# A change to a kernel

A Trainium2 kernel in raw Bass. Each change is traced through the code before it is run; then its result is given, and at the end why.

## The inputs

From the reference program:

~~~python
D_MODEL = 1024
BATCH = 1
SEQ = 256
DEPTH = 1
GRID_W = 64
CTX_LEN = 256
D_CONV = D_MODEL // 2
CONV_K = 3
D_SSM = D_MODEL // 2
SSM_GROUP = 16
N_GROUPS = D_SSM // SSM_GROUP
STATE = 64
N_DIR = 2
D_FF = -(-8 * D_MODEL // (3 * 256)) * 256
D_IN_PROJ = 3 * D_CONV + D_SSM + 2 * D_MODEL
SPLITS = [D_CONV, 2 * D_CONV, 3 * D_CONV, 3 * D_CONV + D_SSM, 3 * D_CONV + D_SSM + D_MODEL]
U_LO, U_HI = 3 * D_CONV, 3 * D_CONV + D_SSM
RMS_EPS = 1e-6
DT_MIN, DT_MAX = 1e-3, 1e-1
kernel_name = "hybrid_shortconv_s5_adaln_prefix_block"
~~~

The reference program's inputs, by name, type and shape:

~~~text
x: float32 [1, 256, 1024]
c: float32 [1, 1024]
ctx: float32 [1, 256, 1024]
c_ctx: float32 [1024]
w_mod: float32 [1, 1024, 6144]
b_mod: float32 [1, 6144]
norm1_g: float32 [1, 1024]
norm2_g: float32 [1, 1024]
w_in: float32 [1, 1024, 4096]
b_in: float32 [1, 4096]
conv_w: float32 [1, 3, 512]
w_out_a: float32 [1, 512, 1024]
lam_re: float32 [1, 2, 32, 64]
lam_im: float32 [1, 2, 32, 64]
log_dt: float32 [1, 2, 32]
b_re: float32 [1, 2, 32, 64, 16]
b_im: float32 [1, 2, 32, 64, 16]
c_re: float32 [1, 2, 32, 16, 64]
c_im: float32 [1, 2, 32, 16, 64]
d_skip: float32 [1, 512]
w_glu: float32 [1, 512, 2048]
b_glu: float32 [1, 2048]
w_o: float32 [1, 1024, 1024]
w_ff_in: float32 [1, 1024, 5632]
w_ff_out: float32 [1, 2816, 1024]
final_g: float32 [1024]
~~~

## The kernel

This version passes the check below. Parts that the changes do not touch are left out, as marked.

~~~python
from contextlib import ExitStack
import concourse.bass as bass
from concourse import mybir
ACT = mybir.ActivationFunctionType
ALU = mybir.AluOpType
F32 = mybir.dt.float32
F32R = mybir.dt.float32r
P = 128
D = 1024
KD = D // P
NT = 256
DC = D // 2
KC = DC // P
DFF = 2816
KF = DFF // P
GRID_W = 64
H = 16
NG = DC // H
NS = 64
DG = 2 * NG
CH = 8
NC = NT // CH
EPS = 1e-6
PI = 3.141592653589793
# ... lines 25 to 28 left out
V_BMOD, V_BIN, V_BGLU, V_N1, V_N2, V_FG, V_CONV = 0, 48, 76, 92, 100, 108, 116
C_GB, C_GC, C_XIN, C_U, C_GA, C_GATEB = 0, DC, 2 * DC, 3 * DC, 4 * DC, 4 * DC + D
N_RAW = 3
UNIT = 2048
HALF = UNIT // 2
N_PIECE = 4
def build(nc, t, out, ctx):
    base = -(-nc.sbuf_base // 64) * 64
# ... lines 37 to 51 stand in the diff
    xT = at("xT", 72, [P, KD, NT])
    xtok2 = at("xtok2", 80, [P, 2, D])
# ... lines 54 to 56 left out
    sq_junk = at("sq_junk", 106, [P, D])
    v_rows = at("v_rows", 104, [2 * NC, NG, CH, H])
    X = at("X", 104, [P, DG, 2 * NC])
    p_rev = at("p_rev", 116, [P, NG, NC])
# ... lines 61 to 67 stand in the diff
    h2_lo = at("h2_lo", 144, [P, KD, NT], F32R)
    piece = at("piece", 152, [P, N_PIECE, D])
    par_b = at("par_b", 168, [P, 2, DG, H])
    par_c = at("par_c", 176, [P, 2, DG, H])
    ya = at("ya", 168, [P, KD, NT])
    sgb = at("sgb", 176, [P, KD, NT])
# ... lines 74 to 80 left out
    s_hi = at("s_hi", 184, [P, KC, NT], F32R)
# ... lines 82 to 86 left out
    s32 = at("s32", 197, [P, KC, NT])
# ... lines 88 to 92 left out
    gv = at("gv", 201, [P, 2, NT])
    cv = at("cv", 203, [P, 2, NT])
    y_rows = at("y_rows", 201, [P, CH, 8, H])
    sg = at("sg", 201, [P, 2, NT])
    end = [205.0]
    def small(name, cols, rows=P):
# ... lines 99 to 105 stand in the diff
    d_diag = at("d_diag", 196.5, [H, 8, H])
    assert end[0] <= 207.7, end[0]
    bank = [ctx.enter_context(nc.psum_tensor(f"bank{i}", [P, 512], F32)) for i in range(8)]
    r_dram = nc.dram_tensor("r_scratch", (NG, H, 240), F32, kind="Internal").ap()
    def sem(name):
        return ctx.enter_context(nc.semaphore(name))
    rows_in_s, lam_s, par_c_s, par_b_s, x_s, ctx_s, pack_s, xtok2_s, out_s, r_out_s, toep_s = (sem(n) for n in (
        "rows_loaded", "lam_loaded", "par_c_loaded", "par_b_loaded", "x_loaded", "ctx_loaded", "packs_loaded",
        "xtok2_loaded", "out_stored", "r_rows_stored", "toep_loaded"))
    raw_full = [sem(f"raw_full{i}") for i in range(N_RAW)]
# ... lines 116 to 122 stand in the diff
        "raw_used mm_done evac_act evac_dve ya_scaled y_mm y_evac s_T s_gelu s_hi_done s_ready "
        "hi_done lo_done sg_ready mrg_ready mul_done m_hi_done m_ready xT_mm xT_evac "
# ... lines 125 to 135 left out
    n_native = len(units)
# ... lines 137 to 141 left out
    split0 = 2 * (n_pre - n_native)
    split1 = split0 + 4
    ffn_slot = [(n_pre + j) % N_RAW for j in range(3)]
    loads, raw_count = [0] * N_RAW, []
    for q, (_, parts) in enumerate(units):
# ... lines 147 to 160 stand in the diff
    def bias_of(col):
        c = V_BIN + (col // P if col < C_U else col // P - KC)
# ... lines 163 to 168 stand in the diff
    def unit_used(q):
        if q < U0_GC:
            return S["u_mm"], q + 1
        if q < U0_OA:
            return S["mm_done"], 2 * (q - U0_GC) + 2
# ... lines 174 to 178 left out
    def _(sp):
        sp.dma_start(crow_in[:, :], t["c_rows"]).then_inc(rows_in_s, 16)
        sp.dma_start(rows_in[:, :], t["vec_rows"]).then_inc(rows_in_s, 16)
# ... lines 182 to 188 stand in the diff
            if old >= 0 and old < n_native:
                sp.wait_ge(*unit_used(old))
            elif old >= 0:
                sp.wait_ge(S["lo_done"], 2 * (old - n_native) + 2)
            for c0, n, src in parts:
                sp.dma_start(kview(raw[:, slot, :], k)[:, :, c0:c0 + n], src).then_inc(raw_full[slot], 16)
        for n in range(16):
            if n >= N_PIECE:
                sp.wait_ge(S["piece_used_pe"], n - N_PIECE + 1)
# ... lines 198 to 203 stand in the diff
            if n == 11:
                load_unit(0)
        for q in range(1, n_pre):
            load_unit(q)
            if q == U0_OA:
                sp.wait_ge(r_out_s, 16 * 4)
                for j in range(CH):
                    sp.dma_start(toep[H * j:H * j + H, :, :],
                                 r_dram[:, :, (CH - 1 - j) * H:(CH - 1 - j) * H + CH * H].rearrange("g h n -> h g n")
                                 ).then_inc(toep_s, 16)
            if q == U0_GLU + 2:
                sp.wait_ge(S["y_mm"], 1)
                sp.dma_start(xtok2[:, :, :], t["x"].rearrange("(a p) d -> p a d", p=P)).then_inc(xtok2_s, 16)
        def load_ffn(j, turn):
            slot = ffn_slot[j]
            if j < 2:
                src = w_fi[:, bass.ds(turn * 256 + j * DFF, 256)].rearrange("(k p) n -> p k n", p=P)
                sp.dma_start(kview(raw[:, slot, :], KD), src).then_inc(raw_full[slot], 16)
            else:
                src = w_fo[bass.ds(turn * 256, 256), :].rearrange("(k p) n -> p k n", p=P)
# ... lines 224 to 236 left out
        for tt in range(2):
            sp.wait_ge(S["fin_act"], tt + 1)
            sp.wait_ge(S["fin_dve"], tt + 1)
            sp.dma_start(out[tt * P:(tt + 1) * P, :], fin[:, tt, :]).then_inc(out_s, 16)
        sp.wait_ge(out_s, 32)
    @block.gpsimd
    def _(pool):
        g = nc.gpsimd
        g.memset(ident[:, :], 0.0).then_inc(S["zeroed"], 1)
# ... lines 246 to 252 stand in the diff
        def mod_piece(m):
            n, k, c = 16 + m, m // 4, m % 4
            if m < N_PIECE:
                pool.wait_ge(S["piece_used_pe"], n - N_PIECE + 1)
            else:
                pool.wait_ge(S["piece_used_dve"], m - N_PIECE + 1)
# ... lines 259 to 264 left out
            g.tensor_tensor(ya[:, f, :], ya[:, f, :], gv[:, f % 2, :], ALU.mult).then_inc(S["ya_scaled"], 1)
# ... lines 266 to 268 left out
        for f in range(KD):
            pool.wait_ge(*evac_count(T_GLU + 4 * (f // 2) + 2 + f % 2))
            if f >= 2:
                pool.wait_ge(S["m_ready"], f - 1)
            g.tensor_tensor(mrg[:, f % 2, :], yb[:, f % 2, :], sgb[:, f, :], ALU.mult).then_inc(S["mul_done"], 1)
            pool.wait_ge(S["mul_done"], f + 1)
# ... lines 275 to 281 stand in the diff
    @block.scalar
    def _(act):
        A, copy = nc.scalar.activation, nc.scalar.copy
        act.wait_ge(lam_s, 16)
        A(sm[:, DT, :], sm[:, LD, :], ACT.Exp).then_inc(S["dt_ready"], 1)
        act.wait_ge(S["lamdt_ready"], 1)
# ... lines 288 to 296 left out
        for tt in range(4):
# ... lines 298 to 301 left out
            A(sq_junk[:, :], xtok[:, tt, :], ACT.Square, accum_out=ssum[:, tt:tt + 1]).then_inc(S["sums_done"], 1)
        act.wait_ge(S["sums_done"], 4)
        A(srow[:, :], ssum[:, :], ACT.Sqrt, bias=epsc[:, 0:1], scale=1.0 / D).then_inc(S["sqrt_done"], 1)
        for k in range(KD):
            act.wait_ge(S["xn_mm"], k + 1)
# ... lines 307 to 317 stand in the diff
                    copy(dst[:, :, 16:128], src[:, :, 0:112])
                    copy(dst[:, :, 0:16], src[:, :, 112:128]).then_inc(S["h_evac"], 1)
# ... lines 320 to 335 stand in the diff
                for jj in range(2):
# ... lines 337 to 342 stand in the diff
                act.wait_ge(S["x_mm"], n - 3)
            copy(b_T[:, n % 4, :], bank[5 + n % 2][:, :]).then_inc(S["b_Tevac"], 1)
        def x_evac(n):
            act.wait_ge(S["x_mm"], n + 1)
            copy(X[:, 4 * n:4 * n + 4, :], bank[(4, 7)[n % 2]][:, 0:256].rearrange("p (g c) -> p g c", g=4)
# ... lines 348 to 355 left out
        def tile_bank(tile):
            act.wait_ge(S["mm_done"], tile + 1)
            return bank[tile % 4][:, 0:NT]
        for tile in range(T_OA):
            if 2 <= tile <= 10:
                ssm_pair(tile - 2)
            if evac_by[tile] == "act":
# ... lines 363 to 365 left out
                A(gv[:, f, :], tile_bank(tile), ACT.Identity, bias=bias_of(C_GC + 256 * q + P * f)).then_inc(S["evac_act"], 1)
        act.wait_ge(S["b_ready"], 16)
# ... lines 368 to 381 stand in the diff
                slot, k, need = q % N_RAW, units[q][0], raw_count[q]
            else:
# ... lines 384 to 413 stand in the diff
            copy(m_hi[:, f, :], mrg[:, f % 2, :]).then_inc(S["m_hi_done"], 1)
        for q in range(4):
            for f in range(2):
                if q:
                    act.wait_ge(*evac_count(T_GLU + 4 * q - 2 + f))
                b = V_BGLU + KD + 2 * q + f
                A(sg[:, f, :], tile_bank(T_GLU + 4 * q + f), ACT.Sigmoid, bias=vecT[:, b:b + 1]).then_inc(S["evac_act"], 1)
# ... lines 421 to 442 left out
        def act_turn(turn, first=False, last=False):
# ... lines 444 to 450 left out
            for j in range(2 if last else 0, 3):
                slot = ffn_slot[j]
# ... lines 453 to 474 left out
        for tt in range(2):
            A(fin[:, tt, DC:D], bank[2 * tt + 1][:, :], ACT.Copy, scale=rstd[:, tt:tt + 1]).then_inc(S["fin_act"], 1)
    @block.vector
    def _(dve):
        v = nc.vector
        steps = [0]
        def step():
            steps[0] += 1
            return steps[0]
        def tt(o, a, b, op):
            return v.tensor_tensor(o, a, b, op)
        def stt(o, a, s, b, op0, op1):
            return v.scalar_tensor_tensor(out=o, in0=a, scalar=s, in1=b, op0=op0, op1=op1)
        def q(i):
            return sm[:, i, :]
        M, AD, SU = ALU.mult, ALU.add, ALU.subtract
# ... lines 491 to 494 left out
        v.tensor_scalar(q(T2), q(T1), 1.0 / (2 * PI), ROUND, M, AD).then_inc(S["dve_step"], 1)
        dve.wait_ge(S["dve_step"], step())
        v.tensor_scalar(q(T2), q(T2), ROUND, None, SU).then_inc(S["dve_step"], 1)
# ... lines 498 to 501 left out
        v.tensor_scalar(q(T1), q(T1), PI_BELOW, -PI_BELOW, ALU.min, ALU.max).then_inc(S["dve_step"], 1)
# ... lines 503 to 520 left out
        v.tensor_scalar(q(NR), e_re[:, 1, :], -1.0, None, AD).then_inc(S["dve_step"], 1)
# ... lines 522 to 551 left out
        for d in range(2):
            dg = slice(NG * d, NG * d + NG)
            o = [tc[:, i, dg, :].rearrange("p g e -> p e g") for i in range(2)]
            src = [(x[:, 0:8, dg] if d == 0 else x[:, 7::-1, dg]) for x in (e_re, e_im)]
# ... lines 556 to 568 left out
            v.tensor_scalar(o[1], t_a2, -1.0, None, M).then_inc(S["dve_step"], 1)
            dve.wait_ge(S["dve_step"], step())
        v.tensor_scalar(e_im[:, 1:9, :], e_im[:, 1:9, :], sgn[:, 0:1], -1.0, M, M).then_inc(S["dve_step"], 1)
# ... lines 572 to 581 left out
        def c_chunk(c):
            for hh in range(2):
                g0 = NG * (c % 2) + 8 * (c // 2) + 4 * hh
                dg = slice(g0, g0 + 4)
                table(c_pow[:, dg, :], par_c, dg, tc[:, 0, dg, :], tc[:, 1, dg, :], CH).then_inc(S["cpow_ready"], 1)
                dve.wait_ge(S["cpow_ready"], 2 * c + hh + 1)
        def r_add(i):
            dve.wait_ge(pack_s, 32)
            if i:
                dve.wait_ge(S["r_added"], i)
            tt(d_diag[:, :, :], ident[0:H, None, 0:H].broadcast_to([H, 8, H]),
# ... lines 593 to 601 stand in the diff
                dve.wait_ge(S["h_ready"], 2 * KD)
            if n >= 2:
                dve.wait_ge(S["b_Tmm"], n - 1)
            d = n // 8
            dg = slice(4 * n, 4 * n + 4)
# ... lines 607 to 609 left out
        def mod_acc_piece(m):
            n, k, c = 16 + m, m // 4, m % 4
            dve.wait_ge(piece2_full[n % N_PIECE], 16 * (m // N_PIECE + 1))
            a = mod_acc[:, c * D:(c + 1) * D]
            if k == 0:
                v.tensor_scalar(a, piece[:, n % N_PIECE, :], csil[:, 0:1], None, M).then_inc(S["piece_used_dve"], 1)
            else:
                dve.wait_ge(S["piece_used_dve"], m - 3)
                stt(a, piece[:, n % N_PIECE, :], csil[:, k:k + 1], a, M, AD).then_inc(S["piece_used_dve"], 1)
        dve.wait_ge(S["sqrt_done"], 1)
        v.reciprocal(rstd[:, :], srow[:, :]).then_inc(S["dve_step"], 1)
# ... lines 621 to 648 stand in the diff
            dve.wait_ge(S["u_T"], r + 1)
            shape = [P, 8, 2 * NC]
            tt(u_pack[:, 8 * r:8 * r + 8, :], bank[(4, 7)[r % 2]][:, :].rearrange("p (g c) -> p g c", g=8),
               bu[:, 8 * r:8 * r + 8, None].broadcast_to(shape), AD).then_inc(S["u_packed"], 1)
        def tile_bank(tile):
            dve.wait_ge(S["mm_done"], tile + 1)
            return bank[tile % 4][:, 0:NT]
        def conv_tile(tile):
            qq, i = tile // 6, tile % 6
            f = i % 2
            if i < 4:
                dve.wait_ge(S["evac_act"], evac_count(6 * qq + f)[1])
                c0 = V_CONV + 2 * qq + f
# ... lines 662 to 665 left out
                v.tensor_scalar(cv[:, f, :], gv[:, f, :], tap[1], None, M).then_inc(S["dve_step"], 1)
                dve.wait_ge(S["dve_step"], step())
                rows = [x[:, f, :].rearrange("p (r c) -> p r c", c=GRID_W) for x in (gv, cv)]
# ... lines 669 to 682 left out
        v.tensor_copy(q(AR[0]), e_re[:, 8, :]).then_inc(S["dve_step"], 1)
        dve.wait_ge(S["dve_step"], step())
        v.tensor_scalar(q(T0), e_im[:, 8, :], sgn[:, 0:1], -1.0, M, M).then_inc(S["dve_step"], 1)
        dve.wait_ge(S["dve_step"], step())
        for k in range(5):
            v.tensor_scalar(q(QI[k]), q(T0), sgn[:, 0:1], None, M).then_inc(S["dve_step"], 1)
# ... lines 689 to 697 left out
        def advance(src, add, dst, k, g0, n_g, n):
# ... lines 699 to 702 left out
            lo, up = slice(0, NS), slice(NS, P)
            tt(t_b[lo], src[up], sm[up, QI[k], gs, None].broadcast_to([NS, n_g, n]), M)
            tt(t_b[up], src[lo], sm[lo, QI[k], gs, None].broadcast_to([NS, n_g, n]), M).then_inc(S["dve_step"], 1)
            dve.wait_ge(S["dve_step"], step())
            tt(t_a, t_a, t_b, AD).then_inc(S["dve_step"], 1)
# ... lines 708 to 714 stand in the diff
            n_g = min(DG, 512 // n)
            Xv = X[:, :, :].rearrange("p g (n s) -> p g n s", s=2 * s)
            for g0 in range(0, DG, n_g):
# ... lines 718 to 726 stand in the diff
        advance(X[:, :, NC + NC // 2 - 1:NC + NC // 2], last, p_st[:, :, 0:1], 4, 0, DG, 1).then_inc(S["dve_step"], 1)
        dve.wait_ge(S["dve_step"], step())
        for k in range(4, -1, -1):
            s = 1 << k
            n = NC // (2 * s)
            n_g = min(DG, 512 // n)
            Xv = X[:, :, 0:NC].rearrange("p g (n s) -> p g n s", s=2 * s)
            Pv = p_st[:, :, :].rearrange("p g (n s) -> p g n s", s=2 * s)
            for g0 in range(DG - n_g, -1, -n_g):
                gs = slice(g0, g0 + n_g)
                done = advance(Pv[:, gs, :, 0], Xv[:, gs, :, s - 1], Pv[:, gs, :, s], k, g0, n_g, n)
                if k == 0:
                    done.then_inc(S["back_done" if g0 else "scan_done"], 1)
                    if g0:
                        dve.wait_ge(S["back_done"], 1)
# ... lines 742 to 750 stand in the diff
            if qq < n_pre:
                split_lo(qq % N_RAW, half, units[qq][0])
            else:
# ... lines 754 to 772 stand in the diff
            tt(m_lo[:, f, :], mrg[:, f % 2, :], m_hi[:, f, :].bitcast(F32), SU).then_inc(S["m_ready"], 1)
        for qq in range(4):
            lo(6 + 2 * qq)
            for f in range(2):
                tile = T_GLU + 4 * qq + 2 + f
                dve.wait_ge(S["evac_act"], evac_count(tile - 2)[1])
# ... lines 779 to 848 left out
    def _(pe):
        mm = nc.tensor.matmul
        pe.wait_ge(S["consts"], n_const)
# ... lines 852 to 879 stand in the diff
                pe.wait_ge(S["xn_evac"], k - 3)
            for tt in range(4):
                last = mm(bank[k % 4][:, tt * P:(tt + 1) * P], xtok[:, tt, k * P:(k + 1) * P], diag[:, tt, :],
# ... lines 883 to 893 stand in the diff
        for half in range(2):
            raw_ready(half)
            wu = kview(raw[:, half, :], KD)
            for k in range(KD):
                pe.wait_ge(S["h_ready"], 2 * k + 2)
                for m in range(4):
# ... lines 900 to 907 stand in the diff
            tile[0] += 1
            if n < 4:
                pe.wait_ge(S["u_rows"], 8 if n < 2 else 16)
            else:
                pe.wait_ge(*evac_count(n - 4))
            return bank[n % 4][:, 0:NT]
# ... lines 914 to 919 left out
        def ssm_pair(i):
            if i < 8:
                for n in (2 * i, 2 * i + 1):
# ... lines 923 to 925 left out
                    for g in range(4):
                        last = nc.tensor.transpose(bank[5 + n % 2][:, g * P:(g + 1) * P], b_half[:, n % 2, g * P:(g + 1) * P],
                                                   ident[:, :])
                    last.then_inc(S["b_Tmm"], 1)
            if i >= 1:
                for n in (2 * i - 2, 2 * i - 1):
# ... lines 932 to 937 stand in the diff
                        if dg >= NG:
                            cols = cols[:, :, ::-1]
                        last = mm(bank[(4, 7)[n % 2]][:, g * 64:(g + 1) * 64], b_T[:, n % 4, g * P:(g + 1) * P], cols,
# ... lines 941 to 957 left out
            if 1 <= n <= 9:
                ssm_pair(n - 1)
# ... lines 960 to 985 stand in the diff
            return mm(o, wl, xh, start=False, stop=final, skip_group_check=True)
        def split_tile(slot, half, f, k_n, x_hi, x_lo):
            o = open_tile()
            wh, wl = (half_of(x, slot, half, k_n)[:, :, f * P:(f + 1) * P] for x in (w_hi, w_lo))
# ... lines 990 to 993 left out
        for q in range(4):
            for half in range(2):
                pe.wait_ge(S["lo_done"], 2 * q + half + 1)
                for f in range(2):
# ... lines 998 to 1005 stand in the diff
                for tt in range(2):
# ... lines 1007 to 1021 stand in the diff
        pe.wait_ge(S["xT_evac"], 4)
        pe.wait_ge(S["zrow_ready"], 1)
        for b in range(4, 8):
            mm(bank[b][:, :], zrow[:, 0:P], zrow[:, P:], start=True, stop=False, skip_group_check=True)
        def ffn_up(k_ready, done):
            for j in range(2):
                for f in range(2):
                    done(j, f)
                    wh, wl = (half_of(x, ffn_slot[j], f, KD) for x in (w_hi, w_lo))
                    for k in range(KD):
                        if k_ready and j == f == 0:
                            pe.wait_ge(S["h2_ready"], k + 1)
                        last = three(bank[2 * j + f][:, 0:NT], wh[:, k, :], wl[:, k, :], h2_hi[:, k, :], h2_lo[:, k, :],
# ... lines 1035 to 1041 stand in the diff
            pe.wait_ge(S["lo_done"], split0 + 2 * j + f + 1)
            pe.wait_ge(*evac_count(T_WO + 4 + 2 * j + f))
        ffn_up(True, first_waits)
        with pe.Fori(1, n_turn) as turn:
# ... lines 1046 to 1049 left out
            for f in range(2):
                pe.wait_ge(S["act_ready"], turn * 2 + (f - 1))
                pe.wait_ge(S["lo_done"], turn * 6 + (split1 - 6 + 4 + f + 1))
                for e in range(KD):
                    wh, wl = out_parts(f, e)
# ... lines 1055 to 1072 left out
        for e in range(KD):
            for f in range(2):
                wh, wl = out_parts(f, e)
# ... lines 1076 to 1083 left out
def kernel(**inputs):
# ... lines 1085 to 1094 left out
    def rows(z):
# ... lines 1096 to 1121 left out
~~~

## The check

Each version is built for the chip and then run in the instruction-level simulator with its race detector on. The run must end, and the outputs must be finite and agree with the reference within bounds. A version can fail by a data race, a semaphore race, a deadlock, NaN or inf, wrong values, a read of memory that it has not written, or a refusal by the build. The simulator fills memory that was never written with NaN and refuses most reads of bytes that still belong to an earlier tile.

## Change 1, to the kernel above

~~~diff
--- before.py
+++ after.py
@@ -37,15 +37,15 @@
     def at(name, kb, shape, dt=F32):
         return nc.alloc_sbuf_tensor_at(name, shape, dt, offset=base + int(kb * 1024))
     raw = at("raw", 0, [P, N_RAW, UNIT])
-    w_hi = at("w_hi", 24, [P, N_RAW, UNIT], F32R)
-    w_lo = at("w_lo", 48, [P, N_RAW, UNIT], F32R)
-    hT = at("hT", 24, [P, KD, CH, 2, NC])
+    w_hi = [at(f"w_hi{i}", 24 + 16 * i, [P, UNIT], F32R) for i in range(N_RAW)]
+    w_lo = [at(f"w_lo{i}", 32 + 16 * i, [P, UNIT], F32R) for i in range(N_RAW)]
+    hT = at("hT", 56, [P, KD, CH, 2, NC])
     xnT = at("xnT", 40, [P, KD, 2 * NT])
     xtok = at("xtok", 56, [P, 4, D])
     b_half = at("b_half", 40, [P, 2, 512])
     b_T = at("b_T", 44, [P, 4, 512])
     gbv = at("gbv", 52, [P, KC, NT])
-    mod_acc = at("mod_acc", 56, [P, 4 * D])
+    mod_acc = at("mod_acc", 24, [P, 4 * D])
     rows_in = at("rows_in", 72, [P, P])
     crow_in = at("crow_in", 72.5, [16, P])
     c_pow = at("c_pow", 72, [P, DG, CH * H])
@@ -61,7 +61,8 @@
     m_hi = at("m_hi", 104, [P, KD, NT], F32R)
     m_lo = at("m_lo", 112, [P, KD, NT], F32R)
     u_pack = at("u_pack", 120, [P, NG, 2 * NC])
-    r_rows = at("r_rows", 128, [H, 8, 256])
+    mod_rows = at("mod_rows", 120, [2, 2 * D])
+    r_rows = at("r_rows", 128, [H, 2, 8, 256])
     p_st = at("p_st", 128, [P, DG, NC])
     toep = at("toep", 136, [P, NG, CH * H])
     h2_hi = at("h2_hi", 136, [P, KD, NT], F32R)
@@ -99,7 +100,7 @@
         end[0] += -(-cols // 8) * 8 / 256
         return at(name, end[0] - -(-cols // 8) * 8 / 256, [rows, cols])
     ident, ones, vecT = small("ident", P), small("ones", P), small("vecT", P)
-    zeros, csil, bu, d_skip = small("zeros", 32), small("csil", 16), small("bu", NG), small("d_skip", NG, H)
+    csil, bu, d_skip = small("csil", 16), small("bu", NG), small("d_skip", NG, H)
     sgn, halfpi, epsc = small("sgn", 1), small("halfpi", 1), small("epsc", 1)
     ssum, srow, rstd = small("ssum", 4), small("srow", 4), small("rstd", 4)
     mod1, gs1, mod2, gs2 = small("mod1", 32), small("gs1", 16), small("mod2", 32), small("gs2", 8)
@@ -116,7 +117,7 @@
     piece_full = [sem(f"piece_full{i}") for i in range(N_PIECE)]
     piece2_full = [sem(f"piece2_full{i}") for i in range(N_PIECE)]
     S = {n: sem(n) for n in (
-        "zeroed consts dt_ready lamdt_ready mag_ready trig_arg sin_done dve_step powers_ready "
+        "mod_rows_ready mod1_T zeroed consts dt_ready lamdt_ready mag_ready trig_arg sin_done dve_step powers_ready "
         "rows_T csil_ready vec_ready sums_done sqrt_done diag_ready xn_mm xn_evac gs_ready h_ready "
         "piece_used_pe piece_used_dve acc_ready mod2_mm mod2_ready "
         "cpow_ready h_mm h_evac r_added u_mm u_rows u_T u_packed b_ready b_Tmm b_Tevac x_mm x_evac back_done rev_ready scan_done "
@@ -147,14 +148,16 @@
         loads[q % N_RAW] += 16 * len(parts)
         raw_count.append(loads[q % N_RAW])
     ffn_raw0 = list(loads)
+    raw_slot = [raw[:, i, :] for i in range(N_RAW)]
     def kview(ap, k):
         return ap.rearrange("p (k n) -> p k n", k=k)
     def half_of(buf, slot, half, k):
         n = UNIT // k // 2
-        return kview(buf[:, slot, :], k)[:, :, half * n:half * n + n]
+        return kview(buf[slot][:, :], k)[:, :, half * n:half * n + n]
     conv_tiles = ["act", "act", "dve", "dve", "dve", "dve"] * 2
     evac_by = conv_tiles + ["act"] * 8 + ["act"] * 16 + ["act", "act", "dve", "dve"] * 4 + ["dve"] * 8
     T_OA, T_GATE, T_GLU, T_WO = 12, 20, 36, 52
+    Y_AT, S_AT = 10, 12
     def evac_count(tile):
         by = evac_by[tile]
         return S["evac_" + by], evac_by[:tile + 1].count(by)
@@ -163,6 +166,8 @@
         return vecT[:, c:c + 1]
     def half_used(n):
         return T_GLU + 2 * n + 2 if n < 8 else T_WO + n - 8 + 1
+    def h_banks(c):
+        return (4, 7) if c % 2 else (5, 6)
     def cut_of(n):
         q = n_native + n // 2
         return units[q][0] if q < n_pre else (KD, KD, 2)[q - n_pre]
@@ -182,7 +187,6 @@
         sp.dma_start(sm[:, 0:3, :], t["lam_pack"]).then_inc(lam_s, 16)
         sp.dma_start(xtok[:, 0:2, :], t["x"].rearrange("(a p) d -> p a d", p=P)).then_inc(x_s, 16)
         sp.dma_start(xtok[:, 2:4, :], t["ctx"].rearrange("(a p) d -> p a d", p=P)).then_inc(ctx_s, 16)
-        sp.dma_start(par_c[:, :, :, :], t["c_pack"]).then_inc(par_c_s, 16)
         def load_unit(q):
             slot, (k, parts) = q % N_RAW, units[q]
             old = q - N_RAW
@@ -198,6 +202,8 @@
             sp.dma_start(piece[:, n % N_PIECE, :], t["w_mod"][(n // 2) * P:(n // 2 + 1) * P, (n % 2) * D:(n % 2 + 1) * D]
                          ).then_inc(piece_full[n % N_PIECE], 16)
             if n == 1:
+                sp.dma_start(par_c[:, :, :, :], t["c_pack"]).then_inc(par_c_s, 16)
+            if n == 13:
                 sp.dma_start(par_b[:, :, :, :], t["b_pack"]).then_inc(par_b_s, 16)
                 sp.dma_start(bu[:, :], t["bu_pack"]).then_inc(pack_s, 16)
                 sp.dma_start(d_skip[:, :], t["d_pack"]).then_inc(pack_s, 16)
@@ -246,7 +252,7 @@
         pool.wait_ge(S["zeroed"], 1)
         g.affine_select(out=ident[:, :], in_=ident[:, :], compare_op=ALU.not_equal, fill=1.0, base=0,
                         pattern=[[-1, P]], channel_multiplier=1).then_inc(S["consts"], 1)
-        for i, (buf, rows, value) in enumerate(((ones, slice(0, P), 1.0), (zeros, slice(0, P), 0.0), (halfpi, slice(0, P), PI / 2),
+        for i, (buf, rows, value) in enumerate(((ones, slice(0, P), 1.0), (halfpi, slice(0, P), PI / 2),
                                  (epsc, slice(0, P), EPS), (sgn, slice(0, NS), 1.0), (sgn, slice(NS, P), -1.0))):
             pool.wait_ge(S["consts"], i + 1)
             g.memset(buf[rows, :], value).then_inc(S["consts"], 1)
@@ -275,7 +281,7 @@
             g.tensor_tensor(mrg[:, f % 2, :], mrg[:, f % 2, :], ya[:, f, :], ALU.add).then_inc(S["mrg_ready"], 1)
         pool.wait_ge(S["mrg_ready"], KD)
         g.memset(zrow[:, :], 0.0).then_inc(S["zrow_ready"], 1)
-    n_const = 7
+    n_const = 6
     LR, LI, LD, DT, MAG, SN, CS, DEN, NR, FR, FI, T0, T1, T2, T3, T4, T5, T6 = range(18)
     AR = [LR, LI, LD, DT, MAG]
     QI = [SN, CS, DEN, NR, FR]
@@ -307,11 +313,11 @@
             copy(xnT[:, k, :], bank[k % 4][:, :]).then_inc(S["xn_evac"], 1)
         def h_rows(c):
             act.wait_ge(S["h_mm"], c + 1)
-            if c % 2 == 0 and c:
-                act.wait_ge(r_out_s, 16 * (c // 2))
+            if c % 2 == 0 and c >= 4:
+                act.wait_ge(r_out_s, 16 * (c // 2 - 1))
             for b in range(2):
-                src = bank[5 + b][0:H, :].rearrange("h (g n) -> h g n", g=4)
-                dst = r_rows[:, 4 * b:4 * b + 4, :]
+                src = bank[h_banks(c)[b]][0:H, :].rearrange("h (g n) -> h g n", g=4)
+                dst = r_rows[:, c // 2 % 2, 4 * b:4 * b + 4, :]
                 if c % 2 == 0:
                     copy(dst[:, :, 128:256], src).then_inc(S["h_evac"], 1)
                 else:
@@ -320,16 +326,18 @@
             if c % 2:
                 act.wait_ge(S["r_added"], c // 2 + 1)
                 act.dma_start(r_dram[8 * (c // 2):8 * (c // 2) + 8, :, :].rearrange("g h n -> h g n"),
-                              r_rows[:, :, 16:256]).then_inc(r_out_s, 16)
-        for c in range(4):
-            h_rows(c)
+                              r_rows[:, c // 2 % 2, :, 16:256]).then_inc(r_out_s, 16)
+        act.wait_ge(S["piece_used_pe"], 16)
+        for b in range(2):
+            copy(mod_rows[:, 512 * b:512 * (b + 1)], bank[4 + b][0:2, :]).then_inc(S["mod_rows_ready"], 1)
         act.wait_ge(S["gs_ready"], 1)
+        act.wait_ge(S["xn_evac"], KD)
         for k in range(KD):
             for s in range(2):
-                A(hT[:, k, :, s, :].rearrange("p j c -> p c j"), xnT[:, k, s * NT:(s + 1) * NT], ACT.Identity, bias=mod1[:, 2 * k + s:2 * k + s + 1],
-                  scale=gs1[:, 2 * k + s:2 * k + s + 1]).then_inc(S["h_ready"], 1)
-        for c in range(4, 8):
-            h_rows(c)
+                A(hT[:, k, :, s, :].rearrange("p j c -> p c j"), xnT[:, k, s * NT:(s + 1) * NT], ACT.Identity,
+                  bias=mod1[:, 2 * k + s:2 * k + s + 1], scale=gs1[:, 2 * k + s:2 * k + s + 1]).then_inc(S["h_ready"], 1)
+        h_rows(0)
+        h_rows(1)
         for half in range(2):
             act.wait_ge(S["u_mm"], half + 1)
             for m in range(4):
@@ -337,6 +345,8 @@
                     copy(v_rows[:, 16 * half:16 * half + 16, 2 * m + jj, :],
                          bank[2 * half + m // 2][NS * jj:NS * jj + NS, 256 * (m % 2):256 * (m % 2) + 256]
                          .rearrange("c (g h) -> c g h", h=H)).then_inc(S["u_rows"], 1)
+            for c in ((2, 3), (4, 5, 6, 7))[half]:
+                h_rows(c)
         def b_T_evac(n):
             act.wait_ge(S["b_Tmm"], n + 1)
             if n >= 4:
@@ -368,14 +378,14 @@
         for f in range(KD):
             copy(ya[:, f, :], tile_bank(T_OA + f)).then_inc(S["evac_act"], 1)
         act.wait_ge(*evac_count(T_OA - 1))
-        for f in range(KD):
-            if f >= 2:
-                act.wait_ge(S["ya_scaled"], f - 1)
-            A(gv[:, f % 2, :], tile_bank(T_GATE + f), ACT.Sigmoid, bias=bias_of(C_GA + P * f)).then_inc(S["evac_act"], 1)
-        for f in range(KD):
-            A(sgb[:, f, :], tile_bank(T_GATE + KD + f), ACT.Sigmoid, bias=bias_of(C_GATEB + P * f)).then_inc(S["evac_act"], 1)
-        act.wait_ge(S["back_done"], 1)
-        copy(p_rev[:, :, :], p_st[:, NG:, ::-1]).then_inc(S["rev_ready"], 1)
+        def gate_tile(f):
+            if f >= KD:
+                dst, c0 = sgb[:, f - KD, :], C_GATEB - D
+            else:
+                dst, c0 = gv[:, f % 2, :], C_GA
+                if f >= 2:
+                    act.wait_ge(S["ya_scaled"], f - 1)
+            A(dst, tile_bank(T_GATE + f), ACT.Sigmoid, bias=bias_of(c0 + P * f)).then_inc(S["evac_act"], 1)
         def hi(n):
             q, half = n_native + n // 2, n % 2
             if q < n_pre:
@@ -384,30 +394,43 @@
                 j = q - n_pre
                 slot, k, need = ffn_slot[j], (KD, KD, 2)[j], ffn_raw0[ffn_slot[j]] + 16
             act.wait_ge(raw_full[slot], need)
+            if n == 0:
+                act.wait_ge(S["mod2_mm"], 1)
+            if n == 2:
+                act.wait_ge(S["mm_done"], T_GATE)
+            if n == 4:
+                act.wait_ge(S["mm_done"], T_GLU)
             if n >= 6:
                 act.wait_ge(S["mm_done"], half_used(n - 6 if cut_of(n - 6) == cut_of(n) else (n - 6) | 1))
             ffn_half(slot, half, k)
         def ffn_half(slot, half, k):
             if k > 2:
-                src, dst = half_of(raw, slot, half, k), half_of(w_hi, slot, half, k)
+                src, dst = half_of(raw_slot, slot, half, k), half_of(w_hi, slot, half, k)
             else:
-                src, dst = raw[:, slot, half * HALF:(half + 1) * HALF], w_hi[:, slot, half * HALF:(half + 1) * HALF]
+                src, dst = (x[slot][:, half * HALF:(half + 1) * HALF] for x in (raw_slot, w_hi))
             copy(dst, src).then_inc(S["hi_done"], 1)
-        for b in range(2):
-            act.wait_ge(S["y_mm"], 1)
-            act.wait_ge(S["ya_scaled"], KD)
-            copy(y_rows[:, :, 4 * b:4 * b + 4, :].rearrange("p i g h -> p g i h"), bank[5 + b][:, :].rearrange("p (g i h) -> p g i h", g=4, i=CH)
-                 ).then_inc(S["y_evac"], 1)
-        act.wait_ge(S["mod2_mm"], 1)
-        hi(0)
-        act.wait_ge(S["s_T"], 1)
-        for b in range(2):
-            src = bank[(4, 7)[b]][:, :].rearrange("p (i g c) -> p g c i", i=4, g=KC)
-            dst = s32[:, :, :].rearrange("p g (c i) -> p g c i", i=CH)[:, :, :, 4 * b:4 * b + 4]
-            A(dst, src, ACT.Gelu_apprx_tanh).then_inc(S["s_gelu"], 1)
-        act.wait_ge(S["s_gelu"], 2)
-        copy(s_hi[:, :, :], s32[:, :, :]).then_inc(S["s_hi_done"], 1)
-        for n in range(1, 6):
+        for f in range(2 * KD):
+            gate_tile(f)
+            if f == Y_AT - 1:
+                act.wait_ge(S["back_done"], 1)
+                copy(p_rev[:, :, :], p_st[:, NG:, ::-1]).then_inc(S["rev_ready"], 1)
+            if f == Y_AT:
+                for b in range(2):
+                    act.wait_ge(S["y_mm"], 1)
+                    act.wait_ge(S["ya_scaled"], KD)
+                    copy(y_rows[:, :, 4 * b:4 * b + 4, :].rearrange("p i g h -> p g i h"),
+                         bank[5 + b][:, :].rearrange("p (g i h) -> p g i h", g=4, i=CH)).then_inc(S["y_evac"], 1)
+            if f == S_AT:
+                act.wait_ge(S["s_T"], 1)
+                for b in range(2):
+                    src = bank[(4, 7)[b]][:, :].rearrange("p (i g c) -> p g c i", i=4, g=KC)
+                    dst = s32[:, :, :].rearrange("p g (c i) -> p g c i", i=CH)[:, :, :, 4 * b:4 * b + 4]
+                    A(dst, src, ACT.Gelu_apprx_tanh).then_inc(S["s_gelu"], 1)
+                act.wait_ge(S["s_gelu"], 2)
+                copy(s_hi[:, :, :], s32[:, :, :]).then_inc(S["s_hi_done"], 1)
+            if f >= 13:
+                hi(f - 13)
+        for n in range(3, 6):
             hi(n)
         def m_hi_of(f):
             act.wait_ge(S["mrg_ready"], f + 1)
@@ -593,9 +616,9 @@
                d_skip[:, 8 * i:8 * i + 8, None].broadcast_to([H, 8, H]), M).then_inc(S["dve_step"], 1)
             dve.wait_ge(S["dve_step"], step())
             dve.wait_ge(S["h_evac"], 4 * i + 4)
-            tt(r_rows[:, :, 128:144], r_rows[:, :, 128:144], r_rows[:, :, 0:16], AD).then_inc(S["dve_step"], 1)
-            dve.wait_ge(S["dve_step"], step())
-            tt(r_rows[:, :, 128:144], r_rows[:, :, 128:144], d_diag[:, :, :], AD).then_inc(S["r_added"], 1)
+            tt(r_rows[:, i % 2, :, 128:144], r_rows[:, i % 2, :, 128:144], r_rows[:, i % 2, :, 0:16], AD).then_inc(S["dve_step"], 1)
+            dve.wait_ge(S["dve_step"], step())
+            tt(r_rows[:, i % 2, :, 128:144], r_rows[:, i % 2, :, 128:144], d_diag[:, :, :], AD).then_inc(S["r_added"], 1)
         def b_chunk(n):
             dve.wait_ge(par_b_s, 16)
             if n < 2:
@@ -621,28 +644,30 @@
         dve.wait_ge(S["dve_step"], step())
         for i in range(4):
             v.tensor_scalar(diag[:, i, :], ident[:, :], rstd[:, i:i + 1], None, M).then_inc(S["diag_ready"], 1)
-        for c in range(7):
+        for c in range(8):
             c_chunk(c)
-            if c == 5:
-                r_add(0)
         dve.wait_ge(S["piece_used_pe"], 16)
+        for b in range(2, 4):
+            v.tensor_copy(mod_rows[:, 512 * b:512 * (b + 1)], bank[4 + b][0:2, :]).then_inc(S["mod_rows_ready"], 1)
+        dve.wait_ge(S["mod1_T"], 1)
         dve.wait_ge(S["vec_ready"], 1)
         tt(mod1[:, :].rearrange("p (f s) -> p f s", s=2), bank[4][:, 0:32].rearrange("p (f s) -> p f s", s=2),
            vecT[:, V_BMOD:V_BMOD + 16, None].broadcast_to([P, 16, 2]), AD).then_inc(S["dve_step"], 1)
         dve.wait_ge(S["dve_step"], step())
         stt(gs1[:, :].rearrange("p (f s) -> p f s", s=2), mod1[:, 16:32].rearrange("p (f s) -> p f s", s=2), 1.0,
             vecT[:, V_N1:V_N1 + KD, None].broadcast_to([P, KD, 2]), AD, M).then_inc(S["gs_ready"], 1)
-        dve.wait_ge(S["xn_evac"], KD)
-        for m in range(4):
+        for m in range(16):
             mod_acc_piece(m)
-        c_chunk(7)
-        r_add(1)
+        r_add(0)
         b_chunk(0)
         b_chunk(1)
-        for m in range(4, 12):
+        for m in range(16, 20):
+            mod_acc_piece(m)
+        r_add(1)
+        for m in range(20, 26):
             mod_acc_piece(m)
         r_add(2)
-        for m in range(12, 16):
+        for m in range(26, 32):
             mod_acc_piece(m)
         r_add(3)
         for r in range(4):
@@ -708,7 +733,6 @@
             dve.wait_ge(S["dve_step"], step())
             return tt(dst, t_a, add, AD)
         dve.wait_ge(S["x_evac"], 16)
-        m_next = 16
         for k in range(4):
             s = 1 << k
             n = NC // s
@@ -718,9 +742,11 @@
                 right = Xv[:, g0:g0 + n_g, :, 2 * s - 1]
                 advance(Xv[:, g0:g0 + n_g, :, s - 1], right, right, k, g0, n_g, n).then_inc(S["dve_step"], 1)
                 dve.wait_ge(S["dve_step"], step())
-                if m_next < 24:
-                    mod_acc_piece(m_next)
-                    m_next += 1
+        dve.wait_ge(S["mod2_mm"], 1)
+        tt(mod2[:, :], bank[4][:, 256:288], vecT[:, V_BMOD + 16:V_BMOD + 48], AD).then_inc(S["mod2_ready"], 1)
+        dve.wait_ge(S["mod2_ready"], 1)
+        stt(gs2[:, :], mod2[:, 2 * KD:3 * KD], 1.0, vecT[:, V_N2:V_N2 + KD], AD, M).then_inc(S["dve_step"], 1)
+        dve.wait_ge(S["dve_step"], step())
         last = X[:, :, 2 * NC - 1:2 * NC]
         dve.wait_ge(S["r_added"], 4)
         dve.wait_ge(r_out_s, 64)
@@ -742,9 +768,6 @@
                 else:
                     done.then_inc(S["dve_step"], 1)
                     dve.wait_ge(S["dve_step"], step())
-        while m_next < 32:
-            mod_acc_piece(m_next)
-            m_next += 1
         def lo(n):
             qq, half = n_native + n // 2, n % 2
             dve.wait_ge(S["hi_done"], n + 1)
@@ -754,19 +777,13 @@
                 split_lo(ffn_slot[qq - n_pre], half, (KD, KD, 2)[qq - n_pre])
         def split_lo(slot, half, k):
             if k > 2:
-                a, h_, o = (half_of(x, slot, half, k) for x in (raw, w_hi, w_lo))
+                a, h_, o = (half_of(x, slot, half, k) for x in (raw_slot, w_hi, w_lo))
             else:
-                a, h_, o = (x[:, slot, half * HALF:(half + 1) * HALF] for x in (raw, w_hi, w_lo))
+                a, h_, o = (x[slot][:, half * HALF:(half + 1) * HALF] for x in (raw_slot, w_hi, w_lo))
             tt(o, a, h_.bitcast(F32), SU).then_inc(S["lo_done"], 1)
-        dve.wait_ge(S["mod2_mm"], 1)
-        tt(mod2[:, :], bank[5][:, 0:32], vecT[:, V_BMOD + 16:V_BMOD + 48], AD).then_inc(S["mod2_ready"], 1)
-        dve.wait_ge(S["mod2_ready"], 1)
-        stt(gs2[:, :], mod2[:, 2 * KD:3 * KD], 1.0, vecT[:, V_N2:V_N2 + KD], AD, M).then_inc(S["dve_step"], 1)
-        dve.wait_ge(S["dve_step"], step())
-        lo(0)
         dve.wait_ge(S["s_hi_done"], 1)
         tt(s_lo[:, :, :], s32[:, :, :], s_hi[:, :, :].bitcast(F32), SU).then_inc(S["s_ready"], 1)
-        for n in range(1, 6):
+        for n in range(6):
             lo(n)
         def m_lo_of(f):
             dve.wait_ge(S["m_hi_done"], f + 1)
@@ -852,28 +869,30 @@
         pe.wait_ge(rows_in_s, 32)
         nc.tensor.transpose(bank[7][:, P:P + 16], crow_in[:, :], ident[0:16, 0:16]).then_inc(S["rows_T"], 1)
         nc.tensor.transpose(bank[7][:, 0:P], rows_in[:, :], ident[:, :]).then_inc(S["rows_T"], 1)
-        mm(bank[4][:, 0:32], ident[:, :], zeros[:, :], start=True, stop=False, skip_group_check=True)
-        def mod_cols(n):
+        def mod_part(n):
             pe.wait_ge(piece_full[n % N_PIECE], 16 * (n // N_PIECE + 1))
-            k, f0 = n // 2, KD * (n % 2)
-            for f in range(KD):
-                last = mm(bank[4][:, 2 * (f0 + f):2 * (f0 + f) + 2], piece[:, n % N_PIECE, f * P:(f + 1) * P],
-                          csil[:, k:16:KD], start=False, stop=k == KD - 1, skip_group_check=True)
+            if n == 1:
+                pe.wait_ge(S["vec_ready"], 1)
+            k = n // 2
+            for j in range(2):
+                last = mm(bank[4 + 2 * (n % 2) + j][0:2, :], csil[:, k:16:KD], piece[:, n % N_PIECE, 512 * j:512 * (j + 1)],
+                          start=k == 0, stop=k == KD - 1)
             last.then_inc(S["piece_used_pe"], 1)
-            return last
         def h_cols(c):
             pe.wait_ge(S["cpow_ready"], 2 * c + 2)
             pe.wait_ge(par_b_s, 16)
-            if c:
-                pe.wait_ge(S["h_evac"], 2 * c)
+            if c == 1:
+                pe.wait_ge(S["gs_ready"], 1)
+            if c >= 2:
+                pe.wait_ge(S["h_evac"], 2 * c - 2)
             for g in range(8):
                 dg = NG * (c % 2) + 8 * (c // 2) + g
-                last = mm(bank[5 + g // 4][0:H, (g % 4) * P:(g % 4 + 1) * P], par_b[:, 0, dg, :], c_pow[:, dg, :],
+                last = mm(bank[h_banks(c)[g // 4]][0:H, (g % 4) * P:(g % 4 + 1) * P], par_b[:, 0, dg, :], c_pow[:, dg, :],
                           start=True, stop=True)
             last.then_inc(S["h_mm"], 1)
         pe.wait_ge(S["csil_ready"], 1)
-        mod_cols(0)
-        mod_cols(1)
+        mod_part(0)
+        mod_part(1)
         pe.wait_ge(S["diag_ready"], 4)
         for k in range(KD):
             if k >= 4:
@@ -883,11 +902,14 @@
                           start=True, stop=True)
             last.then_inc(S["xn_mm"], 1)
             if k % 2:
-                mod_cols(2 + k // 2)
+                mod_part(2 + k // 2)
         for n in range(6, 16):
-            mod_cols(n)
-            if n in (8, 10, 12, 14):
-                h_cols((n - 8) // 2)
+            mod_part(n)
+        pe.wait_ge(S["mod_rows_ready"], 4)
+        for f in range(2 * KD):
+            last = nc.tensor.transpose(bank[4][:, 2 * f:2 * f + 2], mod_rows[:, f * P:(f + 1) * P], ident[0:2, 0:2])
+        last.then_inc(S["mod1_T"], 1)
+        h_cols(0)
         def raw_ready(q):
             pe.wait_ge(raw_full[q % N_RAW], raw_count[q])
         pe.wait_ge(S["xn_evac"], KD)
@@ -900,8 +922,8 @@
                     last = mm(bank[2 * half + m // 2][:, 256 * (m % 2):256 * (m % 2) + 256], hT[:, k, 2 * m:2 * m + 2, :, :].rearrange("p j s c -> p (j s c)"),
                               wu[:, k, :], start=k == 0 and m % 2 == 0, stop=k == KD - 1, skip_group_check=True)
             last.then_inc(S["u_mm"], 1)
-            h_cols(4 + 2 * half)
-            h_cols(5 + 2 * half)
+            for c in ((1, 2, 3), (4, 5, 6, 7))[half]:
+                h_cols(c)
         tile = [0]
         def open_tile():
             n = tile[0]
@@ -932,6 +954,13 @@
                     pe.wait_ge(S["b_Tevac"], n + 1)
                     if n >= 2:
                         pe.wait_ge(S["x_evac"], n - 1)
+                    if n % 2 == 0:
+                        pe.wait_ge(S["piece_used_dve"], 32)
+                        for c in range(2 * n, 2 * n + 4):
+                            last = mm(bank[4][:, 256 + c:257 + c], mod_acc[:, c * P:(c + 1) * P], ones[:, 0:1],
+                                      start=True, stop=True)
+                        if n == 14:
+                            last.then_inc(S["mod2_mm"], 1)
                     for g in range(4):
                         dg = 4 * n + g
                         cols = u_pack[:, dg % NG, :].rearrange("p (s c) -> p s c", s=2)
@@ -960,26 +989,30 @@
         pe.wait_ge(*evac_count(T_OA - 1))
         for n in range(KD):
             native(U0_OA + n // 4, n % 4, KC, gbv)
+        def ssm_output():
+            pe.wait_ge(S["mod2_ready"], 1)
+            pe.wait_ge(S["scan_done"], 1)
+            pe.wait_ge(S["rev_ready"], 1)
+            pe.wait_ge(toep_s, 16 * CH)
+            for g in range(NG):
+                gq, gr = g // 8, g % 8
+                o = bank[5 + gr // 4][NC * gq:NC * gq + NC, (gr % 4) * P:(gr % 4 + 1) * P]
+                mm(o, u_pack[:, g, 0:NC], toep[:, g, :], start=True, stop=False)
+                mm(o, p_st[:, g, :], c_pow[:, g, :], start=False, stop=False)
+                last = mm(o, p_rev[:, g, :], c_pow[:, NG + g, :], start=False, stop=True)
+            last.then_inc(S["y_mm"], 1)
+        def ssm_output_T():
+            pe.wait_ge(S["y_evac"], 2)
+            for i in range(CH):
+                last = nc.tensor.transpose(bank[(4, 7)[i // 4]][:, (i % 4) * P:(i % 4 + 1) * P],
+                                           y_rows[:, i, :, :].rearrange("p g h -> p (g h)"), ident[:, :])
+            last.then_inc(S["s_T"], 1)
         for n in range(2 * KD):
+            if n == Y_AT:
+                ssm_output()
+            if n == S_AT:
+                ssm_output_T()
             native(U0_GATE + n // 2, n % 2, KD, h_lat)
-        pe.wait_ge(S["scan_done"], 1)
-        pe.wait_ge(S["rev_ready"], 1)
-        pe.wait_ge(toep_s, 16 * CH)
-        for g in range(NG):
-            gq, gr = g // 8, g % 8
-            o = bank[5 + gr // 4][NC * gq:NC * gq + NC, (gr % 4) * P:(gr % 4 + 1) * P]
-            mm(o, u_pack[:, g, 0:NC], toep[:, g, :], start=True, stop=False)
-            mm(o, p_st[:, g, :], c_pow[:, g, :], start=False, stop=False)
-            last = mm(o, p_rev[:, g, :], c_pow[:, NG + g, :], start=False, stop=True)
-        last.then_inc(S["y_mm"], 1)
-        pe.wait_ge(S["y_evac"], 2)
-        for i in range(CH):
-            last = nc.tensor.transpose(bank[(4, 7)[i // 4]][:, (i % 4) * P:(i % 4 + 1) * P], y_rows[:, i, :, :].rearrange("p g h -> p (g h)"), ident[:, :])
-        last.then_inc(S["s_T"], 1)
-        pe.wait_ge(S["piece_used_dve"], 32)
-        for c in range(32):
-            last = mm(bank[5][:, c:c + 1], mod_acc[:, c * P:(c + 1) * P], ones[:, 0:1], start=True, stop=True)
-        last.then_inc(S["mod2_mm"], 1)
         def three(o, wh, wl, xh, xl, first, final):
             mm(o, wh, xh, start=first, stop=False, skip_group_check=True)
             mm(o, wh, xl, start=False, stop=False, skip_group_check=True)
@@ -998,8 +1031,6 @@
                     split_tile((n_native + q) % N_RAW, half, f, KC, s_hi, s_lo)
             if q == 0:
                 pe.wait_ge(xtok2_s, 16)
-            if q == 1:
-                pe.wait_ge(S["mod2_ready"], 1)
             if q >= 2:
                 pe.wait_ge(S["xT_evac"], q - 1)
             for k in range(2):
@@ -1007,15 +1038,26 @@
                     last = nc.tensor.transpose(bank[6 - q % 2][:, k * NT + tt * P:k * NT + (tt + 1) * P],
                                                xtok2[:, tt, (2 * q + k) * P:(2 * q + k + 1) * P], ident[:, :])
             last.then_inc(S["xT_mm"], 1)
-        pe.wait_ge(S["m_ready"], KD)
         def sum_squares(f):
             pe.wait_ge(S["sq_ready"], f + 1)
             mm(bank[4][:, 0:NT], ones[:, :], sq[:, f % 2, :], start=f == 0, stop=f == KD - 1).then_inc(S["ss_mm"], 1)
-        for f in range(KD):
+        o4 = [open_tile() for f in range(4)]
+        for k0, k1 in ((0, 6), (6, KD)):
+            for f in range(4):
+                pe.wait_ge(S["lo_done"], 8 + f + 1)
+                wh, wl = (half_of(x, (n_native + 4 + f // 2) % N_RAW, f % 2, KD) for x in (w_hi, w_lo))
+                for k in range(k0, k1):
+                    if f == 0:
+                        pe.wait_ge(S["m_ready"], k + 1)
+                    last = three(o4[f], wh[:, k, :], wl[:, k, :], m_hi[:, k, :], m_lo[:, k, :], k == 0, k == KD - 1)
+                if k1 == KD:
+                    last.then_inc(S["mm_done"], 1)
+        sum_squares(0)
+        sum_squares(1)
+        for f in range(4, KD):
             pe.wait_ge(S["lo_done"], 8 + f + 1)
             split_tile((n_native + 4 + f // 2) % N_RAW, f % 2, 0, KD, m_hi, m_lo)
-            if f >= 2:
-                sum_squares(f - 2)
+            sum_squares(f - 2)
         sum_squares(KD - 2)
         sum_squares(KD - 1)
         pe.wait_ge(S["sqrt2_done"], 1)
@@ -1035,7 +1077,7 @@
                                      k == 0, k == KD - 1)
                     last.then_inc(S[("gate_mm", "up_mm")[j]], 1)
         def out_parts(f, e):
-            return (x[:, ffn_slot[2], f * HALF + e * P:f * HALF + (e + 1) * P] for x in (w_hi, w_lo))
+            return (x[ffn_slot[2]][:, f * HALF + e * P:f * HALF + (e + 1) * P] for x in (w_hi, w_lo))
         def acc(e):
             return bank[4 + e // 2][:, (e % 2) * NT:(e % 2 + 1) * NT]
         def first_waits(j, f):
~~~

### Trace

1. Hunks, in order.
- Layout: `w_hi`/`w_lo` become per-slot tensors; `hT` moves to 56, `mod_acc` to 24. `mod_rows` is new at 120, and `r_rows` becomes `[H, 2, 8, 256]` at 128.
- `zeros` goes and `n_const` becomes 6. New semaphores `mod_rows_ready` and `mod1_T`.
- Helpers: `raw_slot`, `half_of`, `Y_AT`, `S_AT`, `h_banks`.
- SP: `par_c` load moves to n == 1, `par_b`/`bu`/`d_skip` loads to n == 13.
- ACT: `h_rows` uses two banks pairs and two `r_rows` slots, with a changed `r_out_s` wait; it copies `mod_rows`, and `h_rows`, gate, y, s and `hi` work is reordered.
- DVE: r_add slots, reordered `mod_acc_piece`, mod2 from bank 4, reordered `lo`.
- PE: `mod_part`, transposes into bank 4, reordered `h_cols`, mod2 columns inside `ssm_pair`, y work inside the gate loop, four WO tiles in two k passes.

2. Layout. Slot 0 takes 24-40 KiB, slot 1 40-56, slot 2 56-72. `hT` is 8·8·2·32·4 = 16 KiB, 56-72, over `xtok`. ACT waits `xn_evac` KD before writing it, so every PE read of `xtok` has ended. `mod_acc` fills 24-40, slot 0. With 2 u, 6 GC, 2 OA and 8 gate units (from the widths of 256 or 512 columns), `n_native` is 18, so hi(0) is slot 0, hi(2) slot 1, hi(4) slot 2. hi(0) waits `mod2_mm`, hi(2) waits `mm_done` 20 (last `gbv` read), hi(4) waits 36 (last gate tile). Closed.

3. `mod_rows` is 2048·4 = 8 KiB, 120-128, the bytes of `u_pack`. DVE writes `u_pack` after its `mod1_T` wait, which follows the PE reads. `r_rows` is 16 KiB, 128-144, now under `p_st` and the first half of `toep`; both writers wait `r_out_s` 64, the total of four stores. Closed.

4. Constants: one affine_select plus memsets of ones, halfpi, epsc, sgn, sgn gives 6, matching `n_const`.

5. `mod_part`: even n goes to banks 4 and 5, odd n to 6 and 7, each with one accumulation group in `[0:2, :]`. Bank 7 held the row transposes; n == 1 waits `vec_ready`, and `csil_ready` came before. ACT copies banks 4, 5 and DVE banks 6, 7 after `piece_used_pe` 16; `mod_rows_ready` is awaited at its total of 4, so no partial mix satisfies it. Sixteen transposes write bank 4 columns 2f, 2f+1, the (f, s) order that mod1 reads.

6. `h_cols` banks: c = 0 uses 5, 6, free after `mod_rows_ready` 4. c = 1 uses 4, 7 and waits `gs_ready`, which follows the DVE read of bank 4. c = 2 waits `h_evac` 2, c = 3 waits 4, c = 7 waits 12: in each case the evacuation of c-2. Closed.

7. Order of ACT, PE and DVE in this phase. ACT finishes `hT`, then h_rows(0) and (1); the latter waits `r_added` 1. DVE reaches r_add(0) after mod pieces 0-15, fed by pool once PE has used its pieces. PE issues h_cols(1) after the first u half, which needs only `h_ready`. Then h_rows(2), (3) await `r_added` 2, from DVE after b_chunk(0), (1) and pieces 16-19. No cycle.

8. `r_rows` slots and `r_out_s`. The old wait at c = 2 was 16, so one store was outstanding at a time. The new line is `if c % 2 == 0 and c >= 4: act.wait_ge(r_out_s, 16 * (c // 2 - 1))`. By hand:
- c = 1: ACT issues store 0 from slot 0, `.then_inc(r_out_s, 16)`.
- c = 2: no wait on `r_out_s`; slot 1 is filled.
- c = 3: after `r_added` 2, ACT issues store 1 from slot 1, on the same `r_out_s`.
- c = 4: wait `r_out_s` >= 16, then the copy overwrites slot 0.
- c = 6: wait >= 32 with stores 0, 1 and 2 issued.

9. Is store 0 known to be complete before store 1 is issued? The waits between them on ACT are `u_mm`, `h_mm` and `r_added`. r_add(1) on DVE waits `pack_s`, `r_added`, `h_evac` and `dve_step`; none of its printed lines depends on `r_out_s`. PE's `h_cols` waits `h_evac`. So both stores may be in flight at c = 4. The Trainium skill's DMA page says that each participating engine posts its own +1, that completion is not FIFO per issuing engine, and that two DMAs in flight on one semaphore let a wait for the earlier be met by the later's increments. Eight from each store already make 16. The wait at c = 4 can thus be met while store 0 still reads slot 0.

10. Does another wait protect slot 0? The next thing in h_rows(4) after it is the copy into `r_rows[:, 0, 4b.., 128:256]`; `h_mm` 5 only orders PE. Nothing closes it. The kernel's other reused DMA buffers do avoid this: `piece_full` and `raw_full` have a semaphore per slot, and `pack_s`, `toep_s` and `rows_in_s` are awaited at totals. `r_out_s` 64 elsewhere is a total and is sound.

11. mod2: for even n the columns 256+4·(n/2)·… with c from 2n to 2n+3 go to bank 4; `x_evac` n-1 precedes them for n >= 2, so ACT is off that bank. c covers 0..31 over n = 0..14, and `mod2_mm` rises on the last. DVE reads after `x_evac` 16 and `mod2_mm`; `ssm_output` awaits `mod2_ready` before the bank is used again. The `u_packed` wait for n = 0 is in left-out lines.

12. Gate loop: ACT copies `p_rev` after gate 9, PE runs `ssm_output` before tile 10, ACT evacuates y after gate 10, PE transposes before tile 12, ACT reads after gate 12. `y_rows` over `gv` waits `ya_scaled` KD. hi(0) at f = 13 needs unit 18, which follows unit 15, whose tiles end by `mm_done` 32. No cycle.

13. WO: tiles 52-55 hold banks 0-3; k 0-5 then 6-7, with `m_ready` k+1 waited at f = 0. `mm_done` rises per tile in order in the second pass, so `half_used` keeps its meaning. sum_squares(0) and (1) follow tile 55, and tile 56 waits for the evacuation of 52. Closed.

14. Ranking: the one open fault is `r_out_s` at c = 4, repeated at c = 6. It is present in the program's order on every schedule as an ambiguous wait; stale bytes in `r_rows` would only be its possible consequence. The forecast is a semaphore race, with a data race on slot 0 of `r_rows` as the less likely report.

Verdict before the run: it fails with a semaphore race (chance of passing: 14 in 100).

### Result

The version failed with a semaphore race.

~~~text
SemaphoreRace: Activation (I-530) waits for semaphore $109 r_rows_stored >= 16, which can be met by Activation (I-499) (incremented it to 16) and also by Activation (I-518) (incremented it to 32): on hardware the wait may pass after either.
~~~

## Trying a fix

Step 9 found it: I-530 is the wait at `c` = 4, I-499 is store 0 and I-518 is store 1, both counted on `r_rows_stored` ($109). Each store must be issued only after the earlier ones have landed; the same wait frees the slot filled next, at `c` = 6 too.

~~~diff
--- before.py
+++ after.py
@@ -314,6 +314,4 @@
         def h_rows(c):
             act.wait_ge(S["h_mm"], c + 1)
-            if c % 2 == 0 and c >= 4:
-                act.wait_ge(r_out_s, 16 * (c // 2 - 1))
             for b in range(2):
                 src = bank[h_banks(c)[b]][0:H, :].rearrange("h (g n) -> h g n", g=4)
@@ -326,4 +324,6 @@
             if c % 2:
                 act.wait_ge(S["r_added"], c // 2 + 1)
+                if c >= 3:
+                    act.wait_ge(r_out_s, 16 * (c // 2))
                 act.dma_start(r_dram[8 * (c // 2):8 * (c // 2) + 8, :, :].rearrange("g h n -> h g n"),
                               r_rows[:, c // 2 % 2, :, 16:256]).then_inc(r_out_s, 16)
~~~

At `c` = 3, 5 and 7 ACT waits for 16, 32 and 48, the totals of all stores issued so far, so no later store can meet them. Slot 0 is refilled after the wait for 16 and slot 1 after the wait for 32. The waits for 64 stay totals. Each store still overlaps the filling of the other slot, and no cycle arises, since an issued store needs no engine. The remaining risk is a second fault in the reordered phases that this race hid. Chance of passing: 77 in 100.

The patched version passed the check.

The passing run confirms the cause; the patched version was not run on a chip. The patch cures the fault but orders more than needed: no two stores are in flight together. "Each store must be issued only after the earlier ones have landed" is too strong, since a semaphore per slot would do, and at `c` = 7 no slot is reused. "Each store still overlaps the filling of the other slot" fails for the last store.

## Why change 1 failed

A wait for part of a count is sound if its value is a sum of whole increments and every later increment is ordered after the wait or after the increments it counted. Before the change, `if c % 2 == 0 and c:` waited for all earlier stores before the next was issued. A chip is exposed too: by the Trainium skill's DMA page, early engine completions of the later store can fill the count while the earlier store still reads its slot.

The trace in hindsight. The forecast was right, and by the right cause. Steps 8 and 9 decided it, and step 10 rightly found no other wait that protects slot 0.

Step 14 is false in "stale bytes in `r_rows` would only be its possible consequence": the harm would be store 0 sending columns 128 to 255 already overwritten by chunk 4 to `r_scratch`, while `r_rows` itself holds the new bytes. Step 7 is false in two details: the first u half needs more than `h_ready`, since PE also waits `xn_evac` KD and `raw_ready(half)` before it, and of h_rows(2) and (3) only (3) waits `r_added` 2. The patched version ran to its end, so neither closes a cycle there.

Step 2 partly relies on unit counts inferred from left-out lines, and step 11 says that the `u_packed` wait is left out. The pass of the patched version bears out the closed steps in the simulator only.

To carry over. When a staging buffer gets a second slot so that two DMA stores may be in flight, check whether a partial wait on their shared semaphore can be met by the later store; one semaphore per slot, or a wait for the earlier stores before the next is issued, removes that.
